# A change to a kernel

A Trainium2 kernel in Tile for eight cores. Each change is traced through the code before it is run; then its result is given, and at the end why.

## The inputs

From the reference program:

~~~python
D_MODEL = 2048
BATCH = 1
SEQ = 256
DEPTH = 1
N_MEM = 256
CONV_WIDTH = D_MODEL // 2
CONV_K = 3
HG_HEADS = 8
HG_KEY_DIM = 128
HG_VAL_DIM = D_MODEL // 2 // HG_HEADS
HG_FWIDTH = HG_HEADS * HG_KEY_DIM
HG_VWIDTH = HG_HEADS * HG_VAL_DIM
HG_CHUNK = 64
LOG_TINY = 1e-30
MEM_HEADS = 4
MEM_HEAD_DIM = D_MODEL // 2 // MEM_HEADS
MEM_WIDTH = MEM_HEADS * MEM_HEAD_DIM
BRANCH_WIDTH = D_MODEL // 2
N_BRANCH = 3
FFN_DIM = 256 * (-(-8 * D_MODEL // (3 * 256)))
RMS_EPS = 1e-6
IN_SPLITS = [CONV_WIDTH, CONV_WIDTH, CONV_WIDTH,
             HG_FWIDTH, HG_FWIDTH, HG_VWIDTH, HG_VWIDTH,
             MEM_WIDTH,
             D_MODEL, D_MODEL, D_MODEL]
N_IN = sum(IN_SPLITS)
kernel_name = 'hybrid_conv_hgrn2_memxattn_block'
_drawn_inputs = setup_float32
def setup_float32(seed: int = 0) -> dict:
    key = jax.random.key(0)
    ks = jax.random.split(key, 20)
    def nrm(k, shape, scale):
        return jax.random.normal(k, shape, jnp.float32) * scale
    def gain(k):
        return 1.0 + nrm(k, (DEPTH, D_MODEL), 0.02)
    return {
        'x': nrm(ks[0], (BATCH, SEQ, D_MODEL), 1.0),
        'mem': nrm(ks[1], (BATCH, N_MEM, D_MODEL), 1.0),
        'w_in': nrm(ks[2], (DEPTH, D_MODEL, N_IN), D_MODEL ** -0.5),
        'conv_mix_w': nrm(ks[3], (DEPTH, CONV_K, CONV_WIDTH), CONV_K ** -0.5),
        'hg_lower_bounds': nrm(ks[4], (DEPTH, HG_FWIDTH), 0.1),
        'hg_norm_w': 1.0 + nrm(ks[5], (DEPTH, HG_VWIDTH), 0.02),
        'w_mem_kv': nrm(ks[6], (DEPTH, D_MODEL, 2 * MEM_WIDTH), D_MODEL ** -0.5),
        'w_branch': nrm(ks[7], (DEPTH, N_BRANCH, BRANCH_WIDTH, D_MODEL), BRANCH_WIDTH ** -0.5),
        'w_out': nrm(ks[8], (DEPTH, D_MODEL, D_MODEL), D_MODEL ** -0.5),
        'norm_mix_pre': gain(ks[9]),
        'norm_mix_post': gain(ks[10]),
        'norm_mem': gain(ks[11]),
        'norm_ffn_pre': gain(ks[12]),
        'norm_ffn_post': gain(ks[13]),
        'w_ffn_up': nrm(ks[14], (DEPTH, D_MODEL, 2 * FFN_DIM), D_MODEL ** -0.5),
        'conv_ffn_w': nrm(ks[15], (DEPTH, CONV_K, FFN_DIM), CONV_K ** -0.5),
        'conv_ffn_b': nrm(ks[16], (DEPTH, FFN_DIM), 0.01),
        'w_ffn_down': nrm(ks[17], (DEPTH, FFN_DIM, D_MODEL), FFN_DIM ** -0.5),
    }
def setup_float32(seed=0):
    import zlib
    import numpy as np
    out = dict(_drawn_inputs(seed))
    spreads = {}
    factors = {'hg_norm_w': 27.154,
     'norm_mix_post': 3.478,
     'norm_mem': 8.0,
     'norm_ffn_pre': 3.504,
     'norm_ffn_post': 16.631,
     'conv_ffn_b': 24.296}
    for name, (base, spread) in spreads.items():
        noise = np.random.default_rng([zlib.crc32(name.encode()), seed]).standard_normal(out[name].shape)
        drawn = base * np.exp(spread * noise) if base else spread * noise
        out[name] = __import__('jax').numpy.asarray(drawn.astype(out[name].dtype))
    for name, factor in factors.items():
        out[name] = (out[name] * factor).astype(out[name].dtype)
    return out
def setup_inputs():
    return {k: jnp.asarray(v).astype(jnp.bfloat16) for k, v in setup_float32(0).items()}
~~~

## The kernel

This version passes the check below.

~~~python
import numpy as np
import concourse.bass as bass
from concourse import mybir
from concourse.libnrt import CoreAddress, get_dma_mask_from_physical
F32 = mybir.dt.float32
BF = mybir.dt.bfloat16
I8 = mybir.dt.int8
ACTF = mybir.ActivationFunctionType
ALU = mybir.AluOpType
AX = mybir.AxisListType
ALL = ("core_a", "core_b", "hbm")
GROUPS = [list(range(8))]
EPS = 1e-6
TINY = 1e-30
LN2 = 0.6931471805599453
def input_shard_spec():
    return {
        "mem": (None, ALL, None),
        "conv_mix_w": (None, None, ALL),
        "hg_lower_bounds": (None, ALL),
        "hg_norm_w": (None, ALL),
        "w_branch": (None, None, None, ALL),
        "w_out": (None, ALL, None),
        "conv_ffn_w": (None, None, ALL),
        "conv_ffn_b": (None, ALL),
        "w_ffn_down": (None, ALL, None),
    }
def kernel(tc, ins, outs):
    nc = tc.nc
    V, S, PE, GP, SP = nc.vector, nc.scalar, nc.tensor, nc.gpsimd, nc.sync
    out = outs[0]
    pid = SP.snap(SP.partition_id())
    hd = SP.snap(pid // 2)
    parity = SP.snap(pid % 2)
    w_in = ins["w_in"][0]
    w_mkv = ins["w_mem_kv"][0]
    w_up = ins["w_ffn_up"][0]
    w_br = ins["w_branch"][0]
    w_out = ins["w_out"][0]
    w_dn = ins["w_ffn_down"][0]
    import contextlib
    with contextlib.ExitStack() as st:
        cp = st.enter_context(tc.sbuf_pool(name="cp", bufs=1))
        wp = st.enter_context(tc.sbuf_pool(name="wp", bufs=9))
        xp = st.enter_context(tc.sbuf_pool(name="xp", bufs=2))
        tp = st.enter_context(tc.sbuf_pool(name="tp", bufs=1))
        t2 = st.enter_context(tc.sbuf_pool(name="t2", bufs=2))
        pp = st.enter_context(tc.psum_pool(name="pp", bufs=4))
        st.enter_context(tc.manual_schedule(engines={mybir.EngineType.PE, mybir.EngineType.Activation, mybir.EngineType.DVE}))
        ring = [0]
        def ps(shape, dt=F32):
            if ring[0] is not None:
                ring[0] = 1 - ring[0]
            return pp.tile(shape, dt, name="ps", tag="pd" if ring[0] else "ps")
        def big(shape, dt, nm):
            return tp.tile(shape, dt, name=nm, tag="rr", bufs=3)
        warm = cp.tile([128, 512], BF, name="warm")
        V.memset(warm[:], 0.0)
        def keep_warm(n, w=512):
            p = ps([128, 512])
            for _ in range(n):
                PE.matmul(p[:, 0:w], lhsT=warm[:, 0:128], rhs=warm[:, 0:w], start=True, stop=True)
        keep_warm(8)
        idones = cp.tile([128, 256], BF, name="idones")
        ident, ones = idones[:, 0:128], idones[:, 128:256]
        def select(ap, pattern, base, mult, op=ALU.is_ge):
            GP.affine_select(out=ap, in_=ap, pattern=pattern, compare_op=op, fill=0.0, base=base, channel_multiplier=mult)
        GP.memset(ident, 1.0)
        select(ident, [[-1, 128]], 0, 1, ALU.is_equal)
        GP.memset(ones, 1.0 / 128)
        stgA = cp.tile([16, 128], BF, name="stgA")
        S.dma_start(out=stgA[:], in_=ins["norm_mix_pre"][0].rearrange("(k p) -> k p", p=128))
        stf = cp.tile([64, 128], BF, name="stf")
        V.memset(stf[:], 0.0)
        cw, cbias = ins["conv_ffn_w"][0], ins["conv_ffn_b"]
        for i, c0 in enumerate((0, 128, 256, 448, 576)):
            S.dma_start(out=stf[3 * i:3 * i + 3, :], in_=cw[:, c0:c0 + 128])
        S.dma_start(out=stf[15:18, 0:64], in_=cw[:, 384:448])
        S.dma_start(out=stf[18:21, :], in_=cbias[0, 0:384].rearrange("(k p) -> k p", p=128))
        S.dma_start(out=stf[21:23, :], in_=cbias[0, 448:704].rearrange("(k p) -> k p", p=128))
        S.dma_start(out=stf[23:24, 0:64], in_=cbias[0:1, 384:448])
        S.preload_act_table_set("natural_log_exp_and_others")
        blk = cp.tile([128, 2, 128], F32, name="blk")
        masks = cp.tile([128, 7, 128], I8, name="masks")
        stg = cp.tile([64, 128], BF, name="stg")
        fo = tp.tile([128, 2, 256], F32, name="fo", tag="fo")
        sc = tp.tile([128, 2, 128], BF, name="sc")
        u = tp.tile([128, 258], F32, name="u")
        GP.memset(stg[:], 0.0)
        GP.dma_start(out=stg[16:32, :], in_=ins["norm_mem"][0].rearrange("(k p) -> k p", p=128))
        GP.dma_start(out=stg[35:36, :], in_=ins["hg_lower_bounds"][:, :])
        GP.dma_start(out=stg[32:35, :], in_=ins["conv_mix_w"][0])
        GP.dma_start(out=stg[36:37, :], in_=ins["hg_norm_w"][:, :])
        GP.memset(fo[:], 1.0)
        GP.memset(sc[:], 0.0)
        GP.memset(u[:, 0:2], 0.0)
        GP.memset(blk[:], 1.0 / 2048)
        for i, n in enumerate((4, 8)):
            v = blk[:, i, :].rearrange("p (n w) -> p n w", w=n)
            select(v, [[-n, 128 // n], [0, n]], 0, 1)
            select(v, [[n, 128 // n], [0, n]], n - 1, -1)
        GP.memset(masks[:], 0.0)
        for l, w in enumerate((64, 32, 16, 8, 4, 2)):
            v = masks[:, l, :].rearrange("p (n h w) -> p n h w", h=2, w=w)[:, :, 1, :]
            GP.memset(v, 1.0)
            select(v, [[-2 * w, 64 // w], [0, w]], 0, 1)
            select(v, [[2 * w, 64 // w], [0, w]], w - 1, -1)
        GP.memset(masks[:, 6, :], 1.0)
        v = masks[:, 6, :].rearrange("p (n w) -> p n w", w=2)
        select(v, [[-2, 64], [0, 2]], 0, 1)
        select(v, [[2, 64], [1, 2]], 0, -1)
        def cvec(val, nm):
            t = cp.tile([128, 1], F32, name=nm)
            V.memset(t[:], val)
            return t
        epst, two50, ln50, mhalf = cvec(EPS, "epst"), cvec(2.0 ** -50, "two50"), cvec(-50.0 * LN2, "ln50"), cvec(-0.5, "mhalf")
        zero = cvec(0.0, "zero")
        onesf = cp.tile([128, 128], F32, name="onesf")
        V.memset(onesf[:], 1.0)
        bulk = []
        ready = {}
        def load(dst, src, after=None, depth=2, last=True):
            i = SP.dma_start(out=dst, in_=src)
            if after is not None:
                tc.add_manual_dep(i.ins, after.ins.name,
                                  mybir.DependencyInfo(mybir.DependencyClass.Sync, mybir.DependencyReason.DATA),
                                  reason="behind an exchange")
            if len(bulk) >= 7:
                tc.add_manual_dep(i.ins, bulk[-depth].ins.name,
                                  mybir.DependencyInfo(mybir.DependencyClass.Sync, mybir.DependencyReason.DATA),
                                  reason="few bulk loads in flight")
            if last:
                bulk.append(i)
        def chunk(name):
            return wp.tile([128, 16, 256], BF, name=name, tag="w")
        def cols(name, src, off, after=(None, None)):
            t = chunk(name)
            r = src[:, bass.ds(off, 256)].rearrange("(k p) n -> p k n", p=128)
            for h in range(2):
                load(t[:, 8 * h:8 * h + 8, :], r[:, 8 * h:8 * h + 8, :], after[h])
            return t
        xin = xp.tile([128, 2, 2048], BF, name="xin", tag="x8")
        memo = tp.tile([128, 512], BF, name="memo", tag="m1")
        for t in range(2):
            for h in range(2):
                load(xin[:, t, 1024 * h:1024 * h + 1024], ins["x"][0, 128 * t:128 * t + 128, 1024 * h:1024 * h + 1024])
        wP1 = cols("wP1", w_in, hd * 256 + parity * 1024 + 4096)
        SP.dma_start(out=memo[:], in_=ins["mem"][0].rearrange("t (q c) -> (t q) c", q=4))
        wP2 = cols("wP2", w_in, hd * 256 + parity * 3072 + 3072)
        wP5 = cols("wP5", w_in, hd * 256 + parity * 1024 + 1024)
        wP4 = cols("wP4", w_in, (1 - parity) * 7168 + hd * 256)
        rF = cp.tile([128, 256], F32, name="rF")
        rI = cp.tile([128, 256], F32, name="rI")
        rQ, rG, rV, rCB, rCC, rCV = [cp.tile([128, 256], BF, name="r" + n) for n in ("Q", "G", "V", "CB", "CC", "CV")]
        kT = cp.tile([128, 2, 256], BF, name="kT")
        kR = tp.tile([128, 2, 256], BF, name="kR", tag="m3")
        vA, vB = [tp.tile([128, 256], BF, name=n, tag=g) for n, g in (("vA", "ym"), ("vB", "yb"))]
        qT = cp.tile([128, 2, 256], BF, name="qT")
        yr = [cp.tile([128, 8, 256], BF, name="yr%d" % b) for b in range(3)]
        mixr = [cp.tile([128, 8, 256], BF, name="mixr%d" % t) for t in range(2)]
        h2r = [cp.tile([128, 8, 16, 16], BF, name="h2r%d" % t) for t in range(2)]
        mT = xp.tile([128, 8, 8, 32], BF, name="mT", tag="x8")
        hold = tc.collective(replica_groups=GROUPS, sems=14, shared_outs=[
            t[:] for t in [mT, rF, rI, rQ, rG, vA, vB, rCB, rCC, rCV, kR, qT] + yr + mixr + h2r])
        cc = hold.__enter__()
        def pair_send(slot, sends, arrive, count=32):
            sem = cc.sems[slot]
            for arm in tc.SwitchCoreId([mybir.EngineType.Pool], n=128):
                phys = arm.pa.phys
                for dst, src, j in sends(phys % 2):
                    to = CoreAddress.from_physical(phys - phys % 2 + j)
                    cc.remote_dma(dst, src, remote_sem=sem, pid=to.pnc, routing_id=to.rid,
                                  dma_engine_mask=get_dma_mask_from_physical(phys, phys - phys % 2 + j))
            cc.wait_inc(sem, count, acquire=[t for t in arrive])
        def halves(e, even, odd):
            return lambda par: [((odd if par else even)[:], e[:, j, :], j) for j in range(2)]
        junk = big([128, 2048], BF, "junk")
        def trans(src, dst, gain, h, t, eng):
            pt = ps([128, 8, 128], BF)
            for k in range(8):
                kk = 8 * h + k
                PE.transpose(pt[:, k, :], src[:, t, 128 * kk:128 * (kk + 1)], ident)
            nv = {V: 8, S: 0, None: 4}[eng]
            if nv:
                V.tensor_tensor(dst[:, 8 * h:8 * h + nv, 128 * t:128 * (t + 1)], pt[:, 0:nv, :],
                                gain[:, 8 * h:8 * h + nv].unsqueeze(2).to_broadcast([128, nv, 128]), ALU.mult)
            for k in range(nv, 8):
                kk = 8 * h + k
                S.activation(dst[:, kk, 128 * t:128 * (t + 1)], pt[:, k, :], ACTF.Copy, scale=gain[:, kk:kk + 1])
        pstA = ps([128, 16], BF)
        PE.transpose(pstA[:], stgA[:], ident[0:16, 0:16])
        gx = cp.tile([128, 16], F32, name="gx")
        V.tensor_copy(gx[:], pstA[:])
        hT = tp.tile([128, 16, 256], BF, name="hT", tag="hT")
        ssx = cp.tile([128, 2], F32, name="ssx")
        ssm = cp.tile([128, 1], F32, name="ssm")
        rm = cp.tile([128, 1], F32, name="rm")
        trans(xin, hT, gx, 0, 0, V)
        trans(xin, hT, gx, 1, 0, S)
        trans(xin, hT, gx, 0, 1, V)
        trans(xin, hT, gx, 1, 1, None)
        keep_warm(4)
        S.activation(junk[:], xin[:, 0, :], ACTF.Square, accum_out=ssx[:, 0:1])
        junkv = big([128, 2048], BF, "junkv")
        V.scalar_tensor_tensor(junkv[:], xin[:, 1, :], 1.0, xin[:, 1, :], ALU.mult, ALU.mult, accum_out=ssx[:, 1:2])
        def proj2(w, rhs, between=None):
            p = ps([128, 2, 256])
            for c in range(2):
                for k in range(16):
                    PE.matmul(p[:, c, :], lhsT=w[:, k, 128 * c:128 * c + 128], rhs=rhs(k), start=(k == 0), stop=(k == 15))
                if between is not None and c == 0:
                    between()
            return p
        def xk(k):
            return hT[:, k, :]
        par = cp.tile([128, 64], F32, name="par")
        gm = par[:, 16:32]
        rt = cp.tile([128, 2], F32, name="rt")
        dg = tp.tile([128, 2, 128], F32, name="dg")
        mnb = tp.tile([128, 512], BF, name="mnb", tag="m2")
        def stats():
            pst = ps([128, 64], BF)
            PE.transpose(pst[:], stg[:], ident[0:64, 0:64])
            S.activation(rt[:], ssx[:], ACTF.Ln, bias=epst[:], scale=1.0 / 2048)
            S.activation(rt[:], rt[:], ACTF.Exp, scale=-0.5)
            for t in range(2):
                V.tensor_scalar(dg[:, t, :], ident, rt[:, t:t + 1], None, ALU.mult)
            V.tensor_copy(par[:], pst[:])
        def mem_stats():
            prm = ps([128, 1])
            PE.matmul(prm[:], lhsT=blk[:, 0, :], rhs=ssm[:], start=True, stop=True)
            S.activation(rm[:], prm[:], ACTF.Ln, bias=epst[:])
            S.activation(rm[:], rm[:], ACTF.Exp, scale=-0.5)
            V.tensor_scalar(mnb[:], memo[:], rm[:], None, ALU.mult)
        def mem_part():
            pmt = ps([128, 4, 128], BF)
            for k in range(4):
                PE.transpose(pmt[:, k, :], mnb[:, 128 * k:128 * k + 128], ident)
            ms8 = big([128, 8, 256], BF, "ms8")
            ms = ms8[:, 0:2, :].rearrange("p j (k t) -> p (j k) t", k=8)
            for k in range(4):
                V.tensor_tensor(ms.rearrange("p (q k) t -> p k t q", q=4)[:, k, :, :],
                                pmt[:].rearrange("p k (t q) -> p k t q", q=4)[:, k, :, :],
                                gm.rearrange("p (q k) -> p k q", q=4)[:, k, :].unsqueeze(1).to_broadcast([128, 32, 4]),
                                ALU.mult)
            ready["ms"] = V.tensor_copy(ms8[:, 2:8, :].rearrange("p (h j) f -> p h (j f)", j=2),
                                        ms8[:, 0:2, :].rearrange("p j f -> p (j f)").unsqueeze(1).to_broadcast([128, 3, 512]))
            n_ = cc.remote_dma_broadcast_einops(
                mT[:].rearrange("p r k t -> p r (k t)"), ms8[:].rearrange("p s f -> p (s f)"),
                remote_sem=cc.sems[12], rearrange="R p (S f) -> S p R f", sizes=dict(S=8, f=256))
            cc.wait_inc(cc.sems[12], n_, acquire=[mT[:]])
        p1 = proj2(wP1, xk, stats)
        def scaled(p, dt):
            e = big([128, 2, 256], dt, "e") if dt == F32 else t2.tile([128, 2, 256], dt, name="e")
            ready["e"] = V.tensor_tensor(e[:], p[:], Rx[:].unsqueeze(1).to_broadcast([128, 2, 256]), ALU.mult)
            return e
        pr = ps([128, 256])
        PE.matmul(pr[:], lhsT=onesf[:], rhs=dg[:].rearrange("p a b -> p (a b)"), start=True, stop=True)
        Rx = cp.tile([128, 256], F32, name="Rx")
        S.copy(Rx[:], pr[:])
        e1 = scaled(p1, F32)
        S.activation(junk[:, 0:512], memo[:], ACTF.Square, accum_out=ssm[:])
        pair_send(0, halves(e1, rF, rI), [rF[:], rI[:]])
        lb = cp.tile([128, 8], F32, name="lb")
        V.tensor_tensor(lb[:, 0:1], par[:, 35:36], par[:, 35:36], ALU.subtract)
        S.activation(lb[:, 1:2], lb[:, 0:1], ACTF.Exp)
        V.reciprocal(lb[:, 2:3], lb[:, 1:2])
        V.tensor_tensor(lb[:, 3:4], lb[:, 1:2], lb[:, 2:3], ALU.mult)
        V.tensor_tensor(lb[:, 4:5], lb[:, 3:4], lb[:, 3:4], ALU.subtract)
        V.tensor_scalar(lb[:, 4:5], lb[:, 4:5], 0.0, 1.0, ALU.max, ALU.min)
        V.tensor_scalar(lb[:, 5:6], lb[:, 4:5], TINY, None, ALU.add)
        V.tensor_scalar(lb[:, 6:7], lb[:, 4:5], -1.0, 1.0, ALU.mult, ALU.add)
        V.tensor_tensor(lb[:, 7:8], lb[:, 5:6], lb[:, 6:7], ALU.add)
        p2 = proj2(wP2, xk, mem_stats)
        e2 = scaled(p2, BF)
        pair_send(1, halves(e2, rQ, rG), [rQ[:], rG[:]])
        ready2 = ready["e"]
        def t1(nm, shape=(128, 256), dt=F32):
            return tp.tile(list(shape), dt, name=nm, tag=nm)
        def silu_a(z):
            zc = t2.tile([128, 256], F32, name="zc", tag="f1", bufs=4)
            V.tensor_scalar(zc[:], z, -40.0, None, ALU.max)
            S.activation(zc[:], zc[:], ACTF.Exp, scale=-1.0)
            S.activation(zc[:], zc[:], ACTF.Ln, bias=1.0)
            S.activation(zc[:], zc[:], ACTF.Exp, scale=-1.0)
            return zc
        ef, Lf, l2, sg, kt, lf, bt = [t1(n) for n in ("ef", "Lf", "l2", "sg", "kt", "lf", "bt")]
        V.tensor_scalar(ef[:], rF[:], -75.0, None, ALU.max)
        S.activation(ef[:], ef[:], ACTF.Exp, scale=-1.0)
        S.activation(Lf[:], ef[:], ACTF.Ln, bias=two50[:], scale=2.0 ** -50)
        S.activation(l2[:], ef[:], ACTF.Ln, bias=lb[:, 7:8], scale=lb[:, 5:6])
        mem_part()
        wP3 = chunk("wP3")
        for h, dep in enumerate((ready2, ready["ms"])):
            load(wP3[:, 8 * h:8 * h + 8, :],
                 w_mkv[bass.ds(parity * 1024, 1024), bass.ds(hd * 256 + 1024 * h, 256)].rearrange("(k p) n -> p k n", p=128), dep)
        wG = [cols("wG0", w_in, pid * 256 + 8192)]
        wG.append(cols("wG1", w_in, pid * 256 + 8192 + 2048))
        wG.append(cols("wG2", w_in, pid * 256 + 8192 + 4096))
        wBr = []
        for b in range(3):
            t = chunk("wBr%d" % b) if b != 1 else wBr[0]
            o = 8 if b == 1 else 0
            load(t[:, o:o + 8, :], w_br[b].rearrange("(k p) n -> p k n", p=128))
            wBr.append(t)
        wO = chunk("wO")
        wOv = wO[:].rearrange("p a b -> p (a b)").rearrange("p (k n) -> p k n", k=2)
        for h in range(2):
            c = slice(1024 * h, 1024 * h + 1024)
            load(wOv[:, :, c], w_out[:, c].rearrange("(k p) n -> p k n", p=128))
        p5 = proj2(wP5, xk)
        V.scalar_tensor_tensor(lf[:], l2[:], -50.0 * LN2, Lf[:], ALU.add, ALU.subtract)
        for c in range(2):
            s = slice(128 * c, 128 * c + 128)
            V.tensor_tensor_scan(bt[:, s], lf[:, s], zero[:].to_broadcast([128, 128]), 0.0, ALU.add, ALU.add)
        S.activation(sg[:], Lf[:], ACTF.Exp, bias=ln50[:], scale=-1.0)
        odd = lf[:].rearrange("p (n h) -> p n h", h=2)[:, :, 1]
        fov = fo[:].rearrange("p a (n h) -> p a n h", h=2)
        S.activation(fov[:, 0, :, 1], odd, ACTF.Exp)
        S.activation(fov[:, 1, :, 1], odd, ACTF.Exp, scale=-1.0)
        X = tp.tile([128, 7, 256], F32, name="X", tag="X")
        G = tp.tile([128, 7, 256], BF, name="G", tag="G")
        def decay(l, w):
            nb = 128 // w
            bv = bt[:].rearrange("p (n h w) -> p n h w", h=2, w=w)
            xv = X[:, l, :].rearrange("p (n h w) -> p n h w", h=2, w=w)
            ref = bv[:, :, 0, w - 1:w].to_broadcast([128, nb, w])
            V.tensor_tensor(xv[:, :, 0, :], ref, bv[:, :, 0, :], ALU.subtract)
            V.tensor_tensor(xv[:, :, 1, :], bv[:, :, 1, :], ref, ALU.subtract)
        def pair_gram(l, w):
            def vw(t):
                return t.rearrange("p (n h w) -> p n h w", h=2, w=w)
            xv, gv = vw(X[:, l, :]), vw(G[:, l, :])
            V.tensor_tensor(gv[:, :, 0, :], xv[:, :, 0, :], vw(kt[:])[:, :, 0, :], ALU.mult)
            V.tensor_tensor(gv[:, :, 1, :], xv[:, :, 1, :], vw(qt[:])[:, :, 1, :], ALU.mult)
        zq = silu_a(rQ[:])
        LW = (64, 32, 16, 8, 4, 2)
        nref = cp.tile([128, 2], F32, name="nref")
        bc = bt[:].rearrange("p (c n) -> p c n", c=2)
        V.tensor_scalar(nref[:], bc[:, :, 63], -1.0, None, ALU.mult)
        S.activation(X[:, 6, 0:128], bt[:, 0:128], ACTF.Exp, scale=-1.0, bias=bt[:, 127:128])
        S.activation(X[:, 6, 128:256], bt[:, 128:256], ACTF.Exp)
        for c in range(2):
            o = 128 * c
            S.activation(X[:, 0, o:o + 64], bt[:, o:o + 64], ACTF.Exp, scale=-1.0, bias=bt[:, o + 63:o + 64])
            S.activation(X[:, 0, o + 64:o + 128], bt[:, o + 64:o + 128], ACTF.Exp, bias=nref[:, c:c + 1])
        decay(1, 32)
        e5 = scaled(p5, BF)
        pair_send(4, halves(e5, rCC, rCV), [rCC[:], rCV[:]])
        p4 = proj2(wP4, xk)
        V.scalar_tensor_tensor(kt[:], ef[:], lb[:, 6:7], sg[:], ALU.mult, ALU.mult)
        qt = t1("qt")
        V.scalar_tensor_tensor(qt[:], rQ[:], 128.0 ** -0.5, zq[:], ALU.mult, ALU.mult)
        qb = t1("qb", (128, 2, 256), BF)
        GP.tensor_tensor(qb[:, 0, :], qt[:], fo[:, 0, :], ALU.mult)
        GP.tensor_tensor(qb[:, 1, :], kt[:], fo[:, 1, :], ALU.mult)
        for l in (2, 3):
            decay(l, LW[l])
        S.activation(X[:, 1:4, :], X[:, 1:4, :], ACTF.Exp)
        for l in range(4, 6):
            decay(l, LW[l])
        S.activation(X[:, 4:6, :], X[:, 4:6, :], ACTF.Exp)
        rIb = t1("rIb", dt=BF)
        S.copy(rIb[:], rI[:])
        for l in (0, 1):
            pair_gram(l, LW[l])
        e4 = scaled(p4, BF)
        pair_send(3, lambda p: [(rCB[:], e4[:, j, :], j) if p else
                                (qT[:].rearrange("p a b -> p (a b)"), e4[:].rearrange("p a b -> p (a b)"), j)
                                for j in range(2)], [qT[:], rCB[:]])
        GP.tensor_tensor(u[:, 2:258], rCV[:], rCC[:], ALU.mult)
        cv = t1("cv")
        cu = t1("cu")
        for i in range(3):
            GP.tensor_tensor((cu if i else cv)[:], u[:, i:i + 256], par[:, 32 + i:33 + i].to_broadcast([128, 256]), ALU.mult)
            if i:
                GP.tensor_tensor(cv[:], cv[:], cu[:], ALU.add)
        for l in (2, 3, 4, 5):
            pair_gram(l, LW[l])
        pair_gram(6, 128)
        zs = silu_a(rG[:])
        vt = t1("vt", (128, 2, 128), BF)
        mv = t1("mv", (128, 2, 128), BF)
        def tok_major(src, dst):
            p = ps([128, 2, 128], BF)
            for t in range(2):
                PE.transpose(p[:, t, :], src[:, 128 * t:128 * t + 128], ident)
            S.copy(dst[:], p[:])
        tok_major(rIb, vt)
        sct = t1("sct", (128, 128), BF)
        pgs = []
        def grams():
            for l0 in range(0, 8, 2):
                pg = ps([128, 2, 2, 128])
                pgs.append(pg)
                for l in (l0, l0 + 1):
                    if l == 7:
                        PE.matmul(pg[:, 1, 0, :], lhsT=G[:, 6, 0:128], rhs=G[:, 6, 128:256], start=True, stop=True)
                        continue
                    for c in range(2):
                        s = slice(128 * c, 128 * c + 128)
                        if l < 6:
                            PE.matmul(pg[:, l - l0, c, :], lhsT=G[:, l, s], rhs=G[:, l, s], start=True, stop=True)
                        else:
                            PE.matmul(pg[:, 0, c, :], lhsT=qb[:, 1, s], rhs=qb[:, 0, s], start=True, stop=True)
            S.copy(sct[:], pgs[3][:, 1, 0, :])
        def mem_proj(h):
            p = ps([128, 2, 256])
            for c in range(2):
                for k in range(8):
                    PE.matmul(p[:, c, :], lhsT=wP3[:, 8 * h + k, 128 * c:128 * c + 128], rhs=mT[:, :, k, :],
                              start=(k == 0), stop=(k == 7))
            e = t2.tile([128, 2, 256], BF, name="e")
            S.copy(e[:], p[:])
            return p, e
        pk, ek = mem_proj(0)
        pair_send(2, lambda p: [(kR[:].rearrange("p a b -> p (a b)"), ek[:].rearrange("p a b -> p (a b)"), 1 - p)], [kR[:]], 16)
        grams()
        pv, ev = mem_proj(1)
        pair_send(13, lambda p: [((vB if p else vA)[:], ev[:, j, :], j) for j in range(2)], [vA[:], vB[:]])
        def keep_scores(l):
            V.copy_predicated(sc[:], masks[:, l, :].unsqueeze(1).to_broadcast([128, 2, 128]), pgs[l // 2][:, l % 2, :, :])
        gt = [cp.tile([128, 3, 2, 128], BF, name="gt%d" % t) for t in range(2)]
        def gate(zg, b, c, tok):
            sl = slice(128 * tok, 128 * tok + 128)
            p = ps([128, 128])
            for k in range(16):
                PE.matmul(p[:], lhsT=wG[b][:, k, 128 * c:128 * c + 128], rhs=hT[:, k, sl], start=(k == 0), stop=(k == 15))
            V.tensor_tensor(zg[:, b, c, :], p[:], Rx[:, sl], ALU.mult)
        zg0 = tp.tile([128, 3, 2, 128], F32, name="zg", tag="zg")
        zg1 = tp.tile([128, 3, 2, 128], F32, name="zg1", tag="zg1")
        for l in range(7):
            keep_scores(l)
        sgg = tp.tile([128, 256], F32, name="sgg", tag="m2")
        V.scalar_tensor_tensor(sgg[:], rG[:], 1.0, zs[:], ALU.mult, ALU.mult)
        gate(zg0, 0, 0, 0)
        def gather_y(b, src):
            sem = cc.sems[5 + b]
            n = cc.remote_dma_broadcast_einops(yr[b][:], src[:], remote_sem=sem, repeat="R p f -> S p R f")
            cc.wait_inc(sem, n, acquire=[yr[b][:]])
        po = ps([128, 256])
        PE.matmul(po[:, 0:128], lhsT=vt[:, 0, :], rhs=sc[:, 0, :], start=True, stop=True)
        PE.matmul(po[:, 128:256], lhsT=vt[:, 0, :], rhs=sct[:], start=True, stop=False)
        PE.matmul(po[:, 128:256], lhsT=vt[:, 1, :], rhs=sc[:, 1, :], start=False, stop=True)
        osq = t1("osq", dt=BF)
        S.activation(osq[:], po[:], ACTF.Square)
        gate(zg0, 0, 1, 0)
        V.tensor_tensor(kT[:], pk[:], kR[:], ALU.add)
        pn = ps([128, 256])
        PE.matmul(pn[:], lhsT=ones, rhs=osq[:], start=True, stop=True)
        ro = tp.tile([128, 256], F32, name="ro", tag="m1")
        S.activation(ro[:], pn[:], ACTF.Ln, bias=epst[:])
        S.activation(ro[:], ro[:], ACTF.Exp, scale=-0.5)
        V.tensor_tensor(ro[:], ro[:], sgg[:], ALU.mult)
        yb = t1("yb", dt=BF)
        V.scalar_tensor_tensor(yb[:], po[:], par[:, 36:37], ro[:], ALU.mult, ALU.mult)
        gate(zg0, 1, 0, 0)
        ya = t1("ya", dt=BF)
        GP.tensor_tensor(ya[:], rCB[:], cv[:], ALU.mult)
        gather_y(0, ya)
        gather_y(1, yb)
        GP.tensor_tensor(rV[:], vA[:], vB[:], ALU.add)
        pscs, pes = [], []
        for t in range(2):
            psc = ps([128, 256])
            for c in range(2):
                PE.matmul(psc[:], lhsT=qT[:, c, 128 * t:128 * t + 128], rhs=kT[:, c, :], start=(c == 0), stop=(c == 1))
            pscs.append(psc)
        for t in range(2):
            mx = t2.tile([128, 1], F32, name="mx")
            V.reduce_max(mx[:], pscs[t][:], axis=AX.X)
            V.tensor_scalar(mx[:], mx[:], -1.0 / 16, None, ALU.mult)
            pe_ = t2.tile([128, 256], F32, name="pe_", tag="f1", bufs=4)
            sm = t2.tile([128, 1], F32, name="sm")
            S.activation(pe_[:], pscs[t][:], ACTF.Exp, bias=mx[:], scale=1.0 / 16, accum_out=sm[:])
            pes.append((pe_, sm))
        pbs = []
        for pe_, sm in pes:
            V.reciprocal(sm[:], sm[:])
            pb = t2.tile([128, 256], BF, name="pb", tag="hb", bufs=3)
            V.tensor_scalar(pb[:], pe_[:], sm[:], None, ALU.mult)
            pbs.append(pb)
        gate(zg0, 1, 1, 0)
        tok_major(rV, mv)
        gate(zg1, 0, 0, 1)
        pT = tp.tile([128, 2, 256], BF, name="pT", tag="m3")
        ptp = ps([128, 2, 256], BF)
        for t in range(2):
            for m in range(2):
                PE.transpose(ptp[:, m, 128 * t:128 * t + 128], pbs[t][:, 128 * m:128 * m + 128], ident)
        S.copy(pT[:], ptp[:])
        gate(zg0, 2, 0, 0)
        pym = ps([128, 256])
        for m in range(2):
            PE.matmul(pym[:], lhsT=mv[:, m, :], rhs=pT[:, m, :], start=(m == 0), stop=(m == 1))
        ym = t1("ym", dt=BF)
        V.tensor_copy(ym[:], pym[:])
        gather_y(2, ym)
        gate(zg0, 2, 1, 0)
        gate(zg1, 0, 1, 1)
        gate(zg1, 1, 0, 1)
        S.preload_act_table_set("gelu_apprx_tanh_and_others")
        S.activation(gt[0][:], zg0[:], ACTF.Tanh, scale=0.5)
        gb = tp.tile([128, 6, 258], F32, name="gb", tag="X")
        V.memset(gb[:, :, 0:2], 0.0)
        upr = w_up.rearrange("(k p) n -> p k n", p=128)
        wUx = [wp.tile([128, 8, 384], BF, name="wUx%d" % q, tag="w") for q in range(2)]
        wUh = [wp.tile([128, 6, 640], BF, name="wUh%d" % q, tag="w") for q in range(3)]
        wUv = [wp.tile([128, 8, 384], BF, name="wUv%d" % q, tag="w") for q in range(2)]
        def up_load(dst, k0, nk, c0, n, after=None):
            load(dst, upr[:, k0:k0 + nk, bass.ds(pid * 704 + c0, n)], after, 3)
        def up_x(q, after=None):
            for h in (0, 4):
                up_load(wUx[q][:, h:h + 4, :], 8 * q + h, 4, 0, 384, after)
        def up_h(q, h, after=None):
            nk = 4 if q == 2 else 6
            up_load(wUh[q][:, 0:nk, 320 * h:320 * h + 320], 6 * q, nk, 5632 * h + 384, 320, after)
        def up_v():
            for h in range(2):
                up_load(wUv[h][:], 8 * h, 8, 5632, 384)
        wX = big([128, 16, 128], BF, "wX")
        def adjoin(q, copy):
            nk = 4 if q == 2 else 6
            copy(wX[:, 6 * q:6 * q + nk, :].rearrange("p k (s c) -> p k s c", s=2),
                 wUh[q][:, 0:nk, :].rearrange("p k (s c) -> p k s c", s=2)[:, :, :, 0:64])
        FT = [(384, 64, 15, 23), (448, 128, 9, 21), (576, 128, 12, 22), (0, 128, 0, 18), (128, 128, 3, 19), (256, 128, 6, 20)]
        def up_w(c0, value, k):
            if c0 < 384:
                return (wUv if value else wUx)[k // 8][:, k % 8, c0:c0 + 128]
            if c0 == 384:
                return wX[:, k, :]
            w = wUh[min(k // 6, 2)][:, k - 6 * min(k // 6, 2), :]
            return w[:, c0 - 384 + 320 * value:c0 - 256 + 320 * value]
        wD = []
        def down_load(c, after=None):
            t = chunk("wD%d" % c) if c < 2 else tp.tile([128, 16, 256], BF, name="wD2", tag="hT")
            tv = t[:].rearrange("p a b -> p (a b)").rearrange("p (k n) -> p k n", k=2)
            for k in range(2):
                r0, n = FT[2 * c + k][:2]
                load(tv[0:n, k, :], w_dn[r0:r0 + n, :], after)
                wD.append(tv[:, k, :])
        up_x(0)
        gains = {}
        xres = cp.tile([128, 2, 256], BF, name="xres")
        def gain(name):
            gains[name] = cp.tile([128, 256], BF, name="r_" + name)
            src = ins[name][0:1, :].rearrange("o (g c) -> o g c", g=8).to_broadcast([16, 8, 256])
            load(gains[name][:], src, None, 4, False)
        def residual(t):
            load(xres[:, t, :], ins["x"][0, bass.ds(pid * 16 + 128 * t, 16), :].rearrange("t (g c) -> (t g) c", g=8),
                 None, 4, False)
        gain("norm_mix_post")
        gain("norm_ffn_pre")
        residual(0)
        residual(1)
        def send_parts(part, rr, slot):
            n = cc.remote_dma_broadcast_einops(
                rr, part[:], remote_sem=cc.sems[slot], rearrange="R (S t) (g c) -> S (t g) R c",
                sizes=dict(S=8, t=16, g=8, c=256))
            cc.wait_inc(cc.sems[slot], n, acquire=[rr])
        def sum_parts(rr):
            pm = ps([128, 256])
            for r in range(8):
                PE.matmul(pm[:], lhsT=ident, rhs=rr[:, r, :], start=(r == 0), stop=(r == 7))
            return pm
        def rstd_a(v):
            sq = t2.tile([128, 256], BF, name="sqj", tag="hb", bufs=3)
            ss = t2.tile([128, 1], F32, name="ssq")
            S.activation(sq[:], v, ACTF.Square, accum_out=ss[:])
            return ss
        def rstd_b(ss):
            pr = ps([128, 1])
            PE.matmul(pr[:], lhsT=blk[:, 1, :], rhs=ss[:], start=True, stop=True)
            return pr
        def rstd_c(pr, on_act):
            r = t2.tile([128, 1], F32, name="rsd")
            if on_act:
                S.activation(r[:], pr[:], ACTF.Ln, bias=epst[:])
                S.activation(r[:], r[:], ACTF.Exp, scale=-0.5)
            else:
                V.tensor_scalar(r[:], pr[:], EPS, None, ALU.add)
                GP.tensor_tensor(r[:], r[:], mhalf[:], ALU.pow)
            return r
        x1 = tp.tile([128, 2, 256], F32, name="x1", tag="fo")
        def merge_start():
            return ps([128, 2, 2, 128]), ps([128, 2, 128])
        def merge_b(t, c, b, pm):
            ts = slice(128 * t, 128 * t + 128)
            dst = pm[1][:, c, :] if b == 2 else pm[0][:, b, c, :]
            for k in range(8):
                w = wBr[b][:, (8 if b == 1 else 0) + k, 128 * c:128 * c + 128]
                PE.matmul(dst, lhsT=w, rhs=yr[b][:, k, ts], start=(k == 0), stop=(k == 7))
        def weigh_a(t, pm):
            pr = t2.tile([128, 3, 2, 128], F32, name="mpr", bufs=1)
            V.scalar_tensor_tensor(pr[:, 0:2, :, :], gt[t][:, 0:2, :, :], 1.0, pm[0][:], ALU.add, ALU.mult)
            return pr
        def weigh_s(pr):
            V.tensor_tensor(pr[:, 0, :, :], pr[:, 0, :, :], pr[:, 1, :, :], ALU.add)
        def weigh_b(t, pm, pr):
            V.scalar_tensor_tensor(pr[:, 2, :, :], gt[t][:, 2, :, :], 1.0, pm[1][:], ALU.add, ALU.mult)
        def weigh_c(pr, mg):
            V.tensor_tensor(mg[:], pr[:, 0, :, :], pr[:, 2, :, :], ALU.add)
        def mix_out(mg):
            part = big([128, 2048], BF, "part")
            for n in range(4):
                o = slice(512 * n, 512 * n + 512)
                po_ = ps([128, 512])
                for k in range(2):
                    PE.matmul(po_[:], lhsT=mg[:, k, :], rhs=wOv[:, k, o], start=(k == 0), stop=(k == 1))
                if n == 3:
                    S.mul(part[:, 1792:2048], po_[:, 256:512], 0.5)
                    ready["part"] = V.tensor_scalar(part[:, 1536:1792], po_[:, 0:256], 0.5, None, ALU.mult)
                elif n % 2 == 0:
                    S.mul(part[:, o], po_[:], 0.5)
                else:
                    ready["part"] = V.tensor_scalar(part[:, o], po_[:], 0.5, None, ALU.mult)
            return part
        def chain1(t, part, fill=(None, None)):
            send_parts(part, mixr[t][:], 8 + t)
            yield
            pm = sum_parts(mixr[t][:])
            ss = rstd_a(pm[:])
            pg = t2.tile([128, 256], F32, name="pg", tag="f1", bufs=4)
            yield
            pr = rstd_b(ss)
            V.tensor_tensor(pg[:], pm[:], gains["norm_mix_post"][:], ALU.mult)
            r = rstd_c(pr, t == 0)
            if fill[0]:
                fill[0]()
            yield
            V.scalar_tensor_tensor(x1[:, t, :], pg[:], r[:], xres[:, t, :], ALU.mult, ALU.add)
            yield
            ss2 = rstd_a(x1[:, t, :])
            yield
            pr = rstd_b(ss2)
            V.tensor_tensor(pg[:], x1[:, t, :], gains["norm_ffn_pre"][:], ALU.mult)
            r2 = rstd_c(pr, t == 0)
            if fill[1]:
                fill[1]()
            yield
            h2 = t2.tile([128, 256], BF, name="h2", tag="hb", bufs=3)
            V.tensor_scalar(h2[:], pg[:], r2[:], None, ALU.mult)
            yield
            pt = ps([128, 2, 128], BF)
            for c in range(2):
                PE.transpose(pt[:, c, :], h2[:, 128 * c:128 * c + 128], ident)
            hs = t2.tile([128, 8, 2, 16], BF, name="hs")
            ready["hs"] = V.tensor_copy(hs[:].rearrange("p g c t -> p c t g"), pt[:].rearrange("p c (t g) -> p c t g", g=8))
            n = cc.remote_dma_broadcast_einops(
                h2r[t][:].rearrange("p r k t -> p r (k t)"), hs[:].rearrange("p g c t -> p (g c t)"),
                remote_sem=cc.sems[10 + t], repeat="R p f -> S p R f")
            cc.wait_inc(cc.sems[10 + t], n, acquire=[h2r[t][:]])
            yield
        mg0 = t2.tile([128, 2, 128], BF, name="mg")
        pm0 = merge_start()
        for b in (0, 1):
            for c in range(2):
                merge_b(0, c, b, pm0)
        wa0 = weigh_a(0, pm0)
        weigh_s(wa0)
        for c in range(2):
            merge_b(0, c, 2, pm0)
        weigh_b(0, pm0, wa0)
        weigh_c(wa0, mg0)
        gate(zg1, 1, 1, 1)
        pm1 = merge_start()
        wa1 = []
        def fill0():
            merge_b(1, 1, 1, pm1)
        def fill1():
            wa1.append(weigh_a(1, pm1))
            weigh_s(wa1[0])
        ch = chain1(0, mix_out(mg0), (fill0, fill1))
        next(ch)
        up_x(1, ready["part"])
        for q, h in ((0, 0), (0, 1), (1, 0)):
            up_h(q, h, ready["part"])
        gate(zg1, 2, 0, 1)
        gate(zg1, 2, 1, 1)
        psf = ps([128, 64], BF)
        PE.transpose(psf[:], stf[:], ident[0:64, 0:64])
        fpar = cp.tile([128, 64], F32, name="fpar")
        V.tensor_copy(fpar[:], psf[:])
        S.activation(gt[1][:], zg1[:], ACTF.Tanh, scale=0.5)
        S.preload_act_table_set("natural_log_exp_and_others")
        for c in range(2):
            merge_b(1, c, 0, pm1)
        next(ch)
        merge_b(1, 0, 1, pm1)
        for _ in range(3):
            next(ch)
        for c in range(2):
            merge_b(1, c, 2, pm1)
        keep_warm(2)
        for _ in range(2):
            next(ch)
        weigh_b(1, pm1, wa1[0])
        keep_warm(4)
        mg1 = t2.tile([128, 2, 128], BF, name="mg")
        next(ch)
        weigh_c(wa1[0], mg1)
        S.preload_act_table_set("gelu_apprx_tanh_and_others")
        up_h(1, 1, ready["hs"])
        ch1 = chain1(1, mix_out(mg1))
        for h in range(2):
            up_h(2, h, ready["part"])
        up_v()
        gain("norm_ffn_post")
        next(ch1)
        for c in range(3):
            down_load(c)
        ffnr = xp.tile([128, 2, 8, 256], BF, name="ffnr", tag="x8")
        fr = xp.tile([128, 2, 8, 256], BF, name="fr", tag="x8")
        act = tp.tile([128, 2, 6, 128], BF, name="act", tag="G")
        def up_tile(t, c0, value, p=None, ks=range(16)):
            p = ps([128, 128]) if p is None else p
            for k in ks:
                PE.matmul(p[:].rearrange("p (r t) -> p r t", r=8), lhsT=up_w(c0, value, k),
                          rhs=h2r[t][:, :, k, :], start=(k == 0), stop=(k == 15))
            return p
        def up_half(t, between):
            b0 = 128 * t
            ge = tp.tile([128, 6, 128], F32, name="ge", tag="zg1" if t else "zg")
            pv = {}
            late = []
            def flush():
                while late:
                    late.pop()()
            def gate_tile(c, i):
                c0, n, tap0, bias = FT[c]
                p = up_tile(t, c0, False)
                between(i + 0.5)
                if n == 64:
                    pv[c] = p
                S.copy(gb[0:n, c, 2 + b0:130 + b0], p[0:n, :])
                cv_ = t2.tile([128, 128], F32, name="cvf", tag="f1", bufs=4)
                def tap(i):
                    return fpar[0:n, tap0 + i:tap0 + i + 1]
                S.activation(cv_[0:n, :], p[0:n, :], ACTF.Identity, bias=fpar[0:n, bias:bias + 1], scale=tap(2))
                flush()
                between(i + 0.75)
                for j in (1, 0):
                    V.scalar_tensor_tensor(cv_[0:n, :], gb[0:n, c, b0 + j:b0 + j + 128], tap(j), cv_[0:n, :],
                                           ALU.mult, ALU.add)
                late.append(lambda: S.activation(ge[0:n, c, :], cv_[0:n, :], ACTF.Gelu_apprx_tanh))
            def value_tile(c, i):
                if c == 1:
                    flush()
                if FT[c][1] == 64:
                    V.tensor_tensor(act[0:64, t, c, :], pv[c][64:128, :], ge[0:64, c, :], ALU.mult)
                    return
                p = up_tile(t, FT[c][0], True)
                between(i + 0.5)
                V.tensor_tensor(act[:, t, c, :], p[:], ge[:, c, :], ALU.mult)
            def value_tiles(cs, i):
                ptiles = [ps([128, 128]) for _ in cs]
                for h in range(2):
                    for c, p in zip(cs, ptiles):
                        up_tile(t, FT[c][0], True, p, range(8 * h, 8 * h + 8))
                        if h:
                            V.tensor_tensor(act[:, t, c, :], p[:], ge[:, c, :], ALU.mult)
            order = [(gate_tile, 3), (gate_tile, 4), (gate_tile, 5), (gate_tile, 1), (gate_tile, 2), (gate_tile, 0), (value_tile, 1),
                     (value_tile, 0), (value_tile, 2), (value_tiles, (3, 4, 5))]
            for i, (f, c) in enumerate(order):
                f(c, i)
                between(i + 1)
        def down_start():
            return [pp.tile([128, 512], F32, name="pd", tag="pd") for _ in range(4)]
        def down_mm(t, pds, c, n):
            q = FT[c][1]
            PE.matmul(pds[n][:], lhsT=act[0:q, t, c, :], rhs=wD[c][0:q, 512 * n:512 * n + 512], start=(c == 0), stop=(c == 5))
        def down_part(t, pds, cs, between=None):
            for c in cs:
                for n in range(4):
                    down_mm(t, pds, c, n)
                if between is not None:
                    between(c)
        def down_end(t, pds):
            part = big([128, 2048], BF, "part")
            for n in range(4):
                o = 512 * n
                for c in (4, 5):
                    down_mm(t, pds, c, n)
                if n == 3:
                    V.tensor_copy(part[:, o:o + 256], pds[n][:, 0:256])
                    S.copy(part[:, o + 256:o + 512], pds[n][:, 256:512])
                elif n % 2 == 0:
                    S.copy(part[:, o:o + 512], pds[n][:])
                else:
                    V.tensor_copy(part[:, o:o + 512], pds[n][:])
            return part
        def finish(t, pm, ss):
            pr = rstd_b(ss)
            pg = t2.tile([128, 256], F32, name="pg", tag="f1", bufs=4)
            V.tensor_tensor(pg[:], pm[:], gains["norm_ffn_post"][:], ALU.mult)
            r = rstd_c(pr, True)
            fin = t2.tile([128, 256], BF, name="fin", tag="hb", bufs=3)
            ready["fin%d" % t] = V.scalar_tensor_tensor(fin[:], pg[:], r[:], x1[:, t, :], ALU.mult, ALU.add)
            cuts = ((0, 128),) if t == 0 else ((0, 64), (64, 128))
            for i, (a, b) in enumerate(cuts):
                sem = cc.sems[2 + t + i]
                n = cc.remote_dma_broadcast_einops(fr[a:b, t, :, :], fin[a:b, :], remote_sem=sem, repeat="R p f -> S p R f")
                cc.wait_inc(sem, n, acquire=[fr[a:b, t, :, :]])
        def store(t, a, b, eng, after=None):
            dst = out[0, 128 * t:128 * t + 128, :].rearrange("(R t) (g c) -> t g R c", R=8, g=8)[a // 8:b // 8]
            i = eng.dma_start(out=dst.rearrange("t g R c -> (t g) R c"), in_=fr[a:b, t, :, :])
            if after is not None:
                tc.add_manual_dep(i.ins, after.ins.name,
                                  mybir.DependencyInfo(mybir.DependencyClass.Sync, mybir.DependencyReason.DATA),
                                  reason="behind an exchange")
        steps = {3: 1, 3.5: 1, 4: 1, 4.5: 1, 5.5: 1, 5.75: 1, 8.5: 1}
        def during_up(i):
            if i in (1, 2, 4):
                adjoin(i // 2 if i > 2 else i - 1, GP.tensor_copy)
            for _ in range(steps.get(i, 0)):
                next(ch1)
        ring[0] = None
        up_half(0, during_up)
        hold.__exit__(None, None, None)
        hold = tc.collective(replica_groups=GROUPS, sems=5, shared_outs=[ffnr[:], fr[:]])
        cc = hold.__enter__()
        pd0 = down_start()
        down_part(0, pd0, (0, 1))
        def down_0(i):
            if i == 7:
                down_part(0, pd0, (2, 3))
                send_parts(down_end(0, pd0), ffnr[:, 0, :, :], 0)
        up_half(1, down_0)
        S.preload_act_table_set("natural_log_exp_and_others")
        pd1 = down_start()
        rr = ffnr[:, 0, :, :]
        a = big([128, 4, 256], F32, "rsa")
        V.tensor_tensor(a[:], rr[:, 0:4, :], rr[:, 4:8, :], ALU.add)
        V.tensor_tensor(a[:, 0:2, :], a[:, 0:2, :], a[:, 2:4, :], ALU.add)
        m = t2.tile([128, 256], F32, name="rsum", tag="f1", bufs=4)
        V.tensor_tensor(m[:], a[:, 0, :], a[:, 1, :], ALU.add)
        ss = rstd_a(m[:])
        down_part(1, pd1, range(4), lambda c: finish(0, m, ss) if c == 3 else None)
        send_parts(down_end(1, pd1), ffnr[:, 1, :, :], 1)
        keep_warm(4)
        keep_warm(4)
        store(0, 0, 128, SP)
        keep_warm(4)
        pm = sum_parts(ffnr[:, 1, :, :])
        finish(1, pm, rstd_a(pm[:]))
        store(1, 0, 64, SP)
        store(1, 64, 128, S)
        hold.__exit__(None, None, None)
~~~

## The check

Each version is built for the chip and then run in the instruction-level simulator with its race detector on. The run must end, and the outputs must be finite and agree with the reference within bounds. A version can fail by a data race, a semaphore race, a deadlock, NaN or inf, wrong values, a read of memory that it has not written, or a refusal by the build. The simulator fills memory that was never written with NaN and refuses most reads of bytes that still belong to an earlier tile. Tile gives a tile its slot at its first write; tiles of one tag take their slots in the order in which the code first writes them, while other ready work may be reordered; a deadlock over slots is found when the kernel is built.

## Change 1, to the kernel above

~~~diff
--- before.py
+++ after.py
@@ -70,15 +70,9 @@
         GP.memset(ones, 1.0 / 128)
         stgA = cp.tile([16, 128], BF, name="stgA")
         S.dma_start(out=stgA[:], in_=ins["norm_mix_pre"][0].rearrange("(k p) -> k p", p=128))
-        stf = cp.tile([64, 128], BF, name="stf")
-        V.memset(stf[:], 0.0)
-        cw, cbias = ins["conv_ffn_w"][0], ins["conv_ffn_b"]
-        for i, c0 in enumerate((0, 128, 256, 448, 576)):
-            S.dma_start(out=stf[3 * i:3 * i + 3, :], in_=cw[:, c0:c0 + 128])
-        S.dma_start(out=stf[15:18, 0:64], in_=cw[:, 384:448])
-        S.dma_start(out=stf[18:21, :], in_=cbias[0, 0:384].rearrange("(k p) -> k p", p=128))
-        S.dma_start(out=stf[21:23, :], in_=cbias[0, 448:704].rearrange("(k p) -> k p", p=128))
-        S.dma_start(out=stf[23:24, 0:64], in_=cbias[0:1, 384:448])
+        stf = cp.tile([4, 704], BF, name="stf")
+        S.dma_start(out=stf[0:3, :], in_=ins["conv_ffn_w"][0])
+        S.dma_start(out=stf[3:4, :], in_=ins["conv_ffn_b"][:, :])
         S.preload_act_table_set("natural_log_exp_and_others")
         blk = cp.tile([128, 2, 128], F32, name="blk")
         masks = cp.tile([128, 7, 128], I8, name="masks")
@@ -523,7 +517,7 @@
             nk = 4 if q == 2 else 6
             copy(wX[:, 6 * q:6 * q + nk, :].rearrange("p k (s c) -> p k s c", s=2),
                  wUh[q][:, 0:nk, :].rearrange("p k (s c) -> p k s c", s=2)[:, :, :, 0:64])
-        FT = [(384, 64, 15, 23), (448, 128, 9, 21), (576, 128, 12, 22), (0, 128, 0, 18), (128, 128, 3, 19), (256, 128, 6, 20)]
+        FT = [(384, 64), (448, 128), (576, 128), (0, 128), (128, 128), (256, 128)]
         def up_w(c0, value, k):
             if c0 < 384:
                 return (wUv if value else wUx)[k // 8][:, k % 8, c0:c0 + 128]
@@ -678,9 +672,11 @@
         gate(zg1, 2, 0, 1)
         gate(zg1, 2, 1, 1)
         psf = ps([128, 64], BF)
-        PE.transpose(psf[:], stf[:], ident[0:64, 0:64])
+        for i, (c0, n) in enumerate(FT):
+            PE.transpose(psf[0:n, 4 * i:4 * i + 4], stf[:, c0:c0 + n], ident[0:4, 0:4])
         fpar = cp.tile([128, 64], F32, name="fpar")
-        V.tensor_copy(fpar[:], psf[:])
+        V.tensor_copy(fpar[0:64, 0:4], psf[0:64, 0:4])
+        V.tensor_copy(fpar[:, 4:24], psf[:, 4:24])
         S.activation(gt[1][:], zg1[:], ACTF.Tanh, scale=0.5)
         S.preload_act_table_set("natural_log_exp_and_others")
         for c in range(2):
@@ -727,7 +723,7 @@
                 while late:
                     late.pop()()
             def gate_tile(c, i):
-                c0, n, tap0, bias = FT[c]
+                c0, n = FT[c]
                 p = up_tile(t, c0, False)
                 between(i + 0.5)
                 if n == 64:
@@ -735,8 +731,8 @@
                 S.copy(gb[0:n, c, 2 + b0:130 + b0], p[0:n, :])
                 cv_ = t2.tile([128, 128], F32, name="cvf", tag="f1", bufs=4)
                 def tap(i):
-                    return fpar[0:n, tap0 + i:tap0 + i + 1]
-                S.activation(cv_[0:n, :], p[0:n, :], ACTF.Identity, bias=fpar[0:n, bias:bias + 1], scale=tap(2))
+                    return fpar[0:n, 4 * c + i:4 * c + i + 1]
+                S.activation(cv_[0:n, :], p[0:n, :], ACTF.Identity, bias=fpar[0:n, 4 * c + 3:4 * c + 4], scale=tap(2))
                 flush()
                 between(i + 0.75)
                 for j in (1, 0):
@@ -810,10 +806,14 @@
                                   reason="behind an exchange")
         steps = {3: 1, 3.5: 1, 4: 1, 4.5: 1, 5.5: 1, 5.75: 1, 8.5: 1}
         def during_up(i):
-            if i in (1, 2, 4):
-                adjoin(i // 2 if i > 2 else i - 1, GP.tensor_copy)
+            if i == 0.5:
+                adjoin(0, GP.tensor_copy)
+            if i == 2:
+                adjoin(1, S.copy)
             for _ in range(steps.get(i, 0)):
                 next(ch1)
+            if i == 4:
+                adjoin(2, V.tensor_copy)
         ring[0] = None
         up_half(0, during_up)
         hold.__exit__(None, None, None)
~~~

### Trace

1. The diff in order.
 - `stf` becomes `[4, 704]` BF in pool `cp`. One memset and nine DMAs become two DMAs.
 - `FT` loses its two column indices.
 - One `PE.transpose` into `psf` becomes six, `[0:n, 4i:4i+4]`. The copy to `fpar` becomes two copies.
 - `gate_tile` unpacks two values and indexes `fpar` by `4*c`.
 - `during_up` moves `adjoin(0)` to i = 0.5 on GpSimd, `adjoin(1)` to ScalarE at i = 2, and `adjoin(2)` to VectorE at i = 4, after the `ch1` steps.

2. Is every byte of `stf` written? `FFN_DIM` = 256·22 = 5632, and an eighth is 704. `conv_ffn_w[0]` is [3, 704] and fills rows 0–2; `conv_ffn_b[:, :]` is [1, 704] and fills row 3. The transposes read rows 0–3, with columns 384–447, 448–575, 576–703, 0–127, 128–255 and 256–383. All are covered, so the memset has no bytes left to supply. The names `cw` and `cbias` occur nowhere else.

3. Are the six transposes legal? For i = 0 the input is [4, 64], the identity [4, 4] and the output [64, 4]; for i = 1 and i = 5 the output is [128, 4], at columns 4–7 and 20–23. Output and input are both BF. The Trainium skill (PSUM) states that a transpose of 2-byte elements writes two slots as one aligned word. Each run here has four elements and starts at byte 8i, so every pair is an aligned word. A transpose of 2-byte elements never accumulates, so clearing the bank's bits for a later group loses no earlier data. All six lie in one bank on one engine.

4. Does either `fpar` copy read an unwritten PSUM byte? Columns 0–3 were written only on partitions 0–63, and the first copy takes `psf[0:64, 0:4]`. Columns 4–23 were written on all 128 partitions, and the second takes `psf[:, 4:24]`. Columns 24–63 of `fpar` stay unwritten. The largest read is c = 5, column 4·5+3 = 23. For c = 0, `0:n` is 0:64. No read reaches unwritten bytes.

5. Are the values the same? Formerly c = 3 (channels 0–127) used taps at columns 0–2 and bias at 18. Now its taps are columns 12–14, which are rows 0–2 of `stf` at channels 0–127, and its bias is column 15, row 3. For c = 0 taps are columns 0–2 and bias 3, at channels 384–447. For c = 2 they are 8–10 and 11, at 576–703. `down_load` slices `[:2]`, which still yields both entries, and the other uses index `[0]` and `[1]`.

6. Does each `adjoin` run once and before its reader? `up_half` calls `between` with i+0.5, i+0.75 and i+1. The value 0.5 arises only in the first gate tile, 2 only after the second, and 4 only after the fourth. `wX` is read by `up_w(384, ...)` in the sixth gate tile, i = 5. Row groups are 0–5, 6–11 and 12–15, which make sixteen. In `up_half(1, down_0)` nothing rewrites `wX`. Tile tracks the three writers against the matmuls on TensorE and adds the semaphores.

7. Are the copies legal on their engines? Source and destination are SBUF BF views [128, nk, 2, 64], with source steps 640, 320 and 1. ScalarE and VectorE both read and write SBUF. At most one tensor input is involved, so no two-input quadrant question arises.

8. Can ScalarE at i = 2, now in program order, wait on something that ScalarE itself must supply later? It needs both halves of `wUh[1]`. The second load is `up_h(1, 1, ready["hs"])`; that VectorE copy belongs to chain 0, finished before `mix_out(mg1)`. Slots of tag `w`: the ninth tile is `wBr0`, then `wBr2`, `wO`, `wUx0`, `wUx1`, `wUh0`, `wUh1`, `wUh2` reuse those of `wP1`, `wP2`, `wP5`, `wP4`, `wP3`, `wG0`, `wG1`. The last readers of `wG0` and `wG1` are `gate(zg1, 0, 1, 1)` and `gate(zg1, 1, 1, 1)`, both ahead of `up_half(0, ...)`. No load waits on the new copies.

9. VectorE at i = 4 needs `wUh[2]`, whose loads follow `ready["part"]` from the second `mix_out`, also earlier. Putting it after `next(ch1)` changes only its place among VectorE work; the chain's waits concern exchanges issued before it.

10. Tag `rr` has three slots. In order: `junk`, `junkv`, `e`, `ms8`, `part`, `part`, `wX`, `part`, `rsa`, `part`. `wX` takes the slot of `ms8`, long free after its broadcast. The last `part` takes the slot of `wX`, whose last reader is in `up_half(1, ...)`, before `down_end(1, pd1)`. The order has no cycle.

11. Space: `stf` grows from 256 to 1408 bytes per partition. Is there room? `wp` is 9·8192 = 73728 and `xp` 16384. `cp`, with small tiles padded to 32, is 49312: the `yr`, `mixr` and `h2r` tiles take 28672, `gt` and the six small `r` tiles 6144, the rest 14496. `tp` is 60192: `rr` 12288, `hT` 8192, seven gate tiles 7168, `X` 7168, `G` 3584, `zg` and `zg1` 6144, the rest 15648. `t2` is 13056. The sum is 212672.

12. The Trainium skill (SBUF) gives about 208 KiB usable after the descriptor scratch, about 212,800 bytes. The margin is a little over 100 bytes, and the printed tiles fit. Whether the builder takes further bytes is not shown.

13. Weighing: the values, written bytes and waits close. The riskiest new access is the ScalarE copy into `wX[:, 6:12]`, closed by loads whose waits all precede `up_half(0, during_up)`. What remains is the narrow space margin, which on the printed sum still fits. The forecast is a pass.

Verdict before the run: it passes the check (chance of passing: 80 in 100).

### Result

The version passed the check.

## Why change 1 passed

A near version read memory that it had not written, or went out of bounds:

~~~text
concourse.bass_interp.WorkerFailure: Worker process crashed during simulation: 1 (exit code 1), 2 (exit code 1), 3 (exit code 1), 4 (exit code 1), 5 (exit code 1), 6 (exit code 1), 7 (exit code 1), 8 (exit code 1)
Worker 1 raised RuntimeError: Attempt to read data for psum tensor ps_2467 (id: 50) accessed memory that's potentially conflicting with
- ps_2332 (line 54, id: 40)
(The other workers' errors are in this exception's `raised`, and on stderr.)
~~~

From that version to this one:

~~~diff
--- before.py
+++ after.py
@@ -676,5 +676,6 @@
             PE.transpose(psf[0:n, 4 * i:4 * i + 4], stf[:, c0:c0 + n], ident[0:4, 0:4])
         fpar = cp.tile([128, 64], F32, name="fpar")
-        V.tensor_copy(fpar[:], psf[:])
+        V.tensor_copy(fpar[0:64, 0:4], psf[0:64, 0:4])
+        V.tensor_copy(fpar[:, 4:24], psf[:, 4:24])
         S.activation(gt[1][:], zg1[:], ACTF.Tanh, scale=0.5)
         S.preload_act_table_set("natural_log_exp_and_others")
~~~

The place most likely to break was the evacuation of `psf`. The six transposes `PE.transpose(psf[0:n, 4 * i:4 * i + 4], ...)` write only columns 0–23 of the [128, 64] tile, and for i = 0, where n = 64, only partitions 0–63 of columns 0–3.

The passing version reads exactly that: `V.tensor_copy(fpar[0:64, 0:4], psf[0:64, 0:4])` and `V.tensor_copy(fpar[:, 4:24], psf[:, 4:24])`. The later `fpar` reads stay inside it: `4 * c + 3` is at most 23, and c = 0 reads only `0:n` = 0:64.

The near version differs in one statement, `V.tensor_copy(fpar[:], psf[:])`, which also reads columns 24–63 and partitions 64–127 of columns 0–3. Its message refuses a read of "psum tensor ps_2467" that conflicts with "ps_2332". Counted in the order of the `ps(...)` calls, the 50th is `psf` and the 40th is the second tile of `pm0`, both of tag `ps`, which matches the ids 50 and 40. The line named, 54, is the `return pp.tile(...)` of `ps`; the line of the read is not named, but nothing else differs. The rule comes from the check: the simulator refuses most reads of bytes that still belong to an earlier tile.

The original transposed all 64 rows of `stf`, so it wrote all of `psf` and its full copy was legal. On a chip (not run) the near version's stale bytes would reach only `fpar` entries that nothing reads.

The trace in hindsight. Step 4 decided it: the copies match the written rectangle of `psf`, and no `fpar` read leaves it.

Step 9 holds. At i = 4 the `next(ch1)` issues the update of `x1[:, t, :]`, and the only exchange that the chain's work waits for is the one into `mixr[1]`, sent by the first `next(ch1)` before `up_half`. The h2 exchange is sent by the seventh resumption inside `up_half`, at 8.5, after `adjoin(2, V.tensor_copy)`, but its `cc.wait_inc` only declares a count and holds no engine; the later readers of `h2r[1]`, in `up_half(1, down_0)`, wait for it.

Step 11's space sum rests partly on lump figures ("the rest 14496", "the rest 15648") that the page does not derive. The result settles that the build found room, which was the doubt left in step 13, and that the `adjoin` moves cause no deadlock in the simulator.

To carry over. When transposes into a PSUM tile are narrowed, compare the rectangle they write, partitions as well as columns, with the copy that evacuates it and with every later index into the copy.
